# A change to a kernel

A Trainium2 kernel in Tile for eight cores. Each change is traced through the code before it is run; then its result is given, and at the end why.

## The inputs

From the reference program:

~~~python
D_MODEL = 1024
BATCH = 1
SEQ = 512
DEPTH = 2
D_MIX = D_MODEL
W_GROUP = D_MIX // 4
HEAD_DIM = 64
ROT_DIM = HEAD_DIM // 4
ROPE_THETA = 500000.0
Q_BLOCK = 128
EPS = 1e-6
DSA_HEADS = W_GROUP // HEAD_DIM
IDX_HEADS = 8
IDX_DIM = 32
IDX_ROT = IDX_DIM // 4
DSA_TOPK = 256
NSA_HEADS = W_GROUP // HEAD_DIM
CMP_LEN = 32
CMP_STRIDE = 16
SLC_BLOCK = 64
SLC_TOPN = 16
WINDOW = 512
CONV_WIDTH = 3
POOL_GROUPS = 4
POOL_WINDOWS = (2, 4, 8, 16)
POOL_CH = W_GROUP // POOL_GROUPS
D_IN = sum(w for _, w in IN_SPLITS)
kernel_name = "hybrid_parallel_dsa_nsa_conv_pool"
take_rows = jax.vmap(lambda a, i: a[i])
_drawn_inputs = setup_float32
def setup_float32(seed: int = 0) -> dict:
    key = jax.random.key(0)
    ks = jax.random.split(key, 11)
    f32 = jnp.float32
    x = jax.random.normal(ks[0], (BATCH, SEQ, D_MODEL), f32)
    norm_w = 1.0 + 0.1 * jax.random.normal(ks[1], (DEPTH, D_MODEL), f32)
    w_in = jax.random.normal(ks[2], (DEPTH, D_MODEL, D_IN), f32) * D_MODEL ** -0.5
    w_out = jax.random.normal(ks[3], (DEPTH, D_MIX, D_MODEL), f32) * D_MIX ** -0.5
    conv_w = jax.random.normal(ks[4], (DEPTH, CONV_WIDTH, W_GROUP), f32) * CONV_WIDTH ** -0.5
    pe_cmp = 0.02 * jax.random.normal(ks[5], (DEPTH, CMP_LEN, HEAD_DIM), f32)
    w_cmp_k = jax.random.normal(ks[6], (DEPTH, CMP_LEN * HEAD_DIM, HEAD_DIM), f32) * (CMP_LEN * HEAD_DIM) ** -0.5
    w_cmp_v = jax.random.normal(ks[7], (DEPTH, CMP_LEN * HEAD_DIM, HEAD_DIM), f32) * (CMP_LEN * HEAD_DIM) ** -0.5
    pool_w = jax.random.normal(ks[8], (DEPTH, POOL_GROUPS, POOL_CH, POOL_CH), f32) * POOL_CH ** -0.5
    pool_scale = 1.0 + 0.1 * jax.random.normal(ks[9], (DEPTH, W_GROUP), f32)
    final_norm_w = 1.0 + 0.1 * jax.random.normal(ks[10], (D_MODEL,), f32)
    return {"x": x, "norm_w": norm_w, "w_in": w_in, "w_out": w_out, "conv_w": conv_w,
            "pe_cmp": pe_cmp, "w_cmp_k": w_cmp_k, "w_cmp_v": w_cmp_v, "pool_w": pool_w,
            "pool_scale": pool_scale, "final_norm_w": final_norm_w}
def setup_float32(seed=0):
    import zlib
    import numpy as np
    out = dict(_drawn_inputs(seed))
    spreads = {}
    factors = {'pe_cmp': 8.0}
    for name, (base, spread) in spreads.items():
        noise = np.random.default_rng([zlib.crc32(name.encode()), seed]).standard_normal(out[name].shape)
        drawn = base * np.exp(spread * noise) if base else spread * noise
        out[name] = __import__('jax').numpy.asarray(drawn.astype(out[name].dtype))
    for name, factor in factors.items():
        out[name] = (out[name] * factor).astype(out[name].dtype)
    return out
def setup_inputs():
    return {k: jnp.asarray(v).astype(jnp.bfloat16) for k, v in setup_float32(0).items()}
~~~

## The kernel

This version passes the check below. Parts that the changes do not touch are left out, as marked.

~~~python
import ml_dtypes
import numpy as np
import concourse.bass as bass
from concourse.replica_groups import get_cc_xor_peer_info
from concourse import mybir
BF = mybir.dt.bfloat16
F32 = mybir.dt.float32
ALU = mybir.AluOpType
ACT = mybir.ActivationFunctionType
AX = mybir.AxisListType
GROUPS = [list(range(8))]
NEG = -1e30
EPS = 1e-6
DEP = 4
L, D, T = 2, 1024, 512
CMP_N = 31
WINS = (2, 4, 8, 16)
NOSYNC = mybir.DependencyInfo(mybir.DependencyClass.NoSync, mybir.DependencyReason.DATA)
SYNC = mybir.DependencyInfo(mybir.DependencyClass.Sync, mybir.DependencyReason.DATA)
def input_shard_spec():
    return {}
BCOL, FCOL = {}, {}
def _layout(cols, widths):
    off = 0
    for n, w in widths:
        cols[n] = (off, off + w)
        off += w
    return off
NB0 = _layout(BCOL, [("ident", 128), ("ones", 128)])
NB = NB0 + _layout({}, [])
_b = dict(BCOL)
_off = NB0
for _n, _w in (("eq16", 16), ("ind", 4), ("cml", 256), ("et", 64), ("cmpm", 64), ("E", 384), ("perm", 64)):
    BCOL[_n] = (_off, _off + _w)
    _off += _w
NB = _off
NF = _layout(FCOL, [("cs", 48), ("ccos", 32), ("csin", 32), ("winv", 4), ("swap", 128), ("corr", 128), ("pair", 128)])
def _tables():
    q, j = np.meshgrid(np.arange(4), np.arange(16), indexing="ij")
    f32 = np.zeros((8, 128, NF), np.float32)
    b16 = np.zeros((8, 128, NB), np.float32)
    keys = np.arange(512)
    def cs(pos, half):
        inv = 500000.0 ** (-np.arange(half, dtype=np.float32) / np.float32(half))
        ang = pos.astype(np.float32)[:, None] * inv[None, :].astype(np.float32)
        c, s = np.cos(ang), np.sin(ang)
        return np.concatenate([c, c], 1), np.concatenate([-s, s], 1)
    eye = np.eye(128, dtype=np.float32)
    lanes = np.arange(128)
    def put(tab, cols, c, name, off, val, rows=slice(None)):
        a = cols[name][0] + off
        tab[c, rows, a : a + val.shape[-1]] = val
    for c in range(8):
        t = (128 * q + 16 * c + j).reshape(-1)
        c8, s8 = cs(t, 8)
        c4, s4 = cs(t, 4)
        put(f32, FCOL, c, "cs", 0, np.concatenate([c8, s8, c4, s4], 1), slice(0, 64))
        cc, sc = cs(16 * np.arange(32) + 31, 8)
        put(f32, FCOL, c, "ccos", 0, np.concatenate([cc.T, np.ones((48, 32))], 0), slice(0, 64))
        put(f32, FCOL, c, "csin", 0, np.concatenate([sc.T, np.zeros((48, 32))], 0), slice(0, 64))
        perm = np.zeros((64, 64))
        for i in range(16):
            perm[(i + 8) % 16, i] = 1
        put(b16, BCOL, c, "perm", 0, perm, slice(0, 64))
        for ch in range(2):
            lo, hi = WINS[2 * ch], WINS[2 * ch + 1]
            win = np.where(lanes < 64, lo, hi).astype(np.float32)
            put(f32, FCOL, c, "winv", 2 * ch, (1.0 / win)[:, None])
            put(f32, FCOL, c, "winv", 2 * ch + 1, np.where(lanes < 64, 0.0, 1.0 / win)[:, None])
            put(f32, FCOL, c, "corr", 64 * ch, win[:, None] / np.minimum(t[None, :] + 1, win[:, None]))
        put(f32, FCOL, c, "swap", 0, eye[(lanes + 64) % 128])
        put(f32, FCOL, c, "pair", 0, (lanes[:, None] % 64 == lanes[None, :] % 64) / 1024.0)
        put(b16, BCOL, c, "ident", 0, eye)
        put(b16, BCOL, c, "ones", 0, np.full((128, 128), 1.0 / 1024))
        r64 = np.arange(64)
        put(b16, BCOL, c, "eq16", 0, (r64[:, None] % 16 == np.arange(16)[None, :]) / 16.0, slice(0, 64))
        put(b16, BCOL, c, "ind", 0, (r64[:, None] // 16 == np.arange(4)[None, :]) * 1.0, slice(0, 64))
        for half in range(2):
            ks = keys[256 * half : 256 * half + 256]
            put(b16, BCOL, c, "cml", 0, np.where(ks[None, :] <= t[:, None], 0, NEG), slice(64 * half, 64 * half + 64))
        for par in range(2):
            put(b16, BCOL, c, "et", 32 * par, (np.arange(32)[None, :] == lanes[:, None] % 16 + 16 * par) * 1.0)
        for tl in range(2):
            rows = t[32 * tl : 32 * tl + 32]
            n = np.arange(32)
            ok = (16 * n[None, :] + 31 <= rows[:, None]) & (n[None, :] < CMP_N)
            put(b16, BCOL, c, "cmpm", 32 * tl, np.tile(np.where(ok, 0, NEG), (4, 1)))
        for e, (tl, half) in enumerate(((0, 0), (1, 0), (1, 1))):
            base = 64 * half + 32 * tl
            m = np.zeros((128, 128))
            for h in range(4):
                for r in range(32):
                    m[base + r, 32 * h + r] = 1
            put(b16, BCOL, c, "E", 128 * e, m)
    return f32, b16.astype(ml_dtypes.bfloat16)
def bc(ap, axis, n):
    v = ap.unsqueeze(axis)
    shape = list(v.shape)
    shape[axis] = n
    return v.to_broadcast(shape)
class Planner:
    def __init__(self):
        self.events, self.now, self.held, self.freed, self.urgent = {}, 0.0, set(), {}, set()
    def mark(self, name):
        self.events[name] = self.now
    def unlock(self, name):
        self.held.remove(name)
        self.freed[name] = self.now
    def run(self, streams, keep_warm):
        free = {}
        live = [[0.0, rank, g, next(g, None)] for rank, g in enumerate(streams)]
        while True:
            best = None
            for st in live:
# ... lines 115 to 129 left out
                else:
                    start = max(st[0], free.get(want[0], 0.0))
                key = (start - (0.5 if st[1] in self.urgent else 0.0), st[1])
                if best is None or key < best[0]:
                    best = (key, st, start)
# ... lines 135 to 152 left out
def kernel(tc, ins, outs):
    nc = tc.nc
    out = outs[0]
    pid = nc.partition_id()
    tf, tb16 = _tables()
    f32_dram = nc.inline_tensor(tf)
    b16a_dram = nc.inline_tensor(np.ascontiguousarray(tb16[0, :, :NB0]))
    b16b_dram = nc.inline_tensor(np.ascontiguousarray(tb16[:, :, NB0:]))
    with (
        tc.sbuf_pool(name="sb", bufs=1) as sb,
        tc.psum_pool(name="ps", bufs=1) as ps,
    ):
        def S(shape, dt, name, tag=None, bufs=1):
            return sb.tile(shape, dt, name=name, tag=tag or name.split("_")[0], bufs=bufs)
        def P(shape, dt, name, tag, bufs):
            return ps.tile(shape, dt, name=name, tag=tag, bufs=bufs)
        V, A, G, M = nc.vector, nc.scalar, nc.gpsimd, nc.tensor
        dma = nc.sync.dma_start
        A.preload_act_table_set("natural_log_exp_and_others")
        epsc = S([128, 1], F32, "epsc")
# ... lines 173 to 175 left out
        def after(d, *on):
            for o in on:
                tc.add_manual_dep(d.ins, o.ins.name, SYNC, reason="paced load")
        def behind(i, *on):
            for o in on:
                tc.add_manual_dep(i.ins, o.ins.name, NOSYNC, reason="issue order")
            return i
# ... lines 183 to 189 left out
        for l in range(L):
            wi_.append(S([128, 8, 3380], BF, f"win{l}"))
            wo.append(S([128, 8, 1024], BF, f"wo{l}"))
            pw.append(S([128, 2, 128], BF, f"pw{l}"))
            wc.append(S([128, 4, 128], BF, f"wc{l}"))
            G.memset(wc[l][:], 0.0)
        vrow2 = S([16, 128], BF, "vrow2")
# ... lines 197 to 201 left out
        for q in range(4):
            (nc.scalar, nc.sync)[q % 2].dma_start(out=xr[16 * q : 16 * q + 16, :], in_=xv[q, bass.ds(pid, 1)].rearrange("o j d -> (o j) d"))
        A.dma_start(out=vrow2[0:12, :], in_=ins["conv_w"].rearrange("l j (c p) -> (l j c) p", p=128))
        A.dma_start(out=vrow2[12:16, :], in_=ins["pool_scale"].rearrange("l (c p) -> (l c) p", p=128))
        bulk = []
        def load(dst, src, *on):
            d = dma(out=dst, in_=src)
            if len(bulk) >= DEP:
                after(d, bulk[-DEP])
                behind(d, bulk[-1])
            after(d, *on)
            bulk.append(d)
        def load_w(l, a, b, *on):
            st = (4 if b - a > 300 else 8) // (2 if on else 1)
            for k in range(0, 8, st):
                load(wi_[l][:, k : k + st, a:b], wv[l][:, k : k + st, a:b], *on)
        load(wi_[0][:, 4:8, 256:680], wv[0][:, 4:8, 256:680])
        dma(out=b16[:, NB0:NB], in_=b16b_dram[bass.ds(pid, 1)].rearrange("o p f -> (o p) f"))
        f32 = S([128, NF], F32, "f32")
        dma(out=f32[:], in_=f32_dram[bass.ds(pid, 1)].rearrange("o p f -> (o p) f"))
        load_w(0, 1192, 1588)
        load_w(0, 936, 1192)
# ... lines 224 to 230 left out
        def load_cmp(l):
            for hf, nm in enumerate(("w_cmp_k", "w_cmp_v")):
                v = ins[nm][l].rearrange("(a c t d) e -> a c d t e", a=2, c=8, t=2)
                for a in range(2):
                    dma(out=wc[l][64 * hf : 64 * hf + 64, 2 * a : 2 * a + 2, 64 * hf : 64 * hf + 64],
                        in_=v[a, bass.ds(pid, 1)].rearrange("o d t e -> (o d) t e"))
        def B(name, off=0, n=None):
            a, b = BCOL[name]
            return b16[:, a + off : (b if n is None else a + off + n)]
        def F(name, off=0, n=None):
            a, b = FCOL[name]
            return f32[:, a + off : (b if n is None else a + off + n)]
        ident, ones = B("ident"), B("ones")
        E = {(0, 0): B("E", 0, 128), (1, 0): B("E", 128, 128), (1, 1): B("E", 256, 128)}
        cml = B("cml")
        def keep_warm(n, tag="mmB"):
            if n > 0:
                d = P([128, 512], F32, f"warm{len(warmed)}", tag, 2 if tag == "S" else 1)
                warmed.append(d)
                for _ in range(n):
                    M.matmul(d[:, 0:256], lhsT=ident, rhs=b16[:, 0:256], start=True, stop=True)
# ... lines 252 to 265 left out
        def vec_table():
            vps2 = P([128, 16], BF, "vps2", "big", 1)
            M.transpose(vps2[:], vrow2[:], ident[0:16, 0:16])
            V.tensor_copy(vec[:], vps2[:])
        def tap_tables(l):
            cdg[l] = S([128, 6, 128], BF, f"cdg{l}")
            for i in range(6):
                V.tensor_scalar(out=cdg[l][:, i, :], in0=ident, scalar1=vec[:, 6 * l + i : 6 * l + i + 1], scalar2=None, op0=ALU.mult)
        def pe_table():
            pps = P([128, 64], BF, "pps", "big", 1)
            M.transpose(pps[:], perow[:], ident[0:64, 0:64])
            A.copy(peT[:], pps[:])
            G.tensor_copy(pesel[:], peT[:].rearrange("p (a j) -> p a j", j=16)[:, :, bass.ds(2 * pid, 2)])
        def pool_tables(l):
            pwf[l] = S([128, 2, 128], BF, f"pwf{l}")
            pwu[l] = S([128, 2, 128], BF, f"pwu{l}")
            for ch in range(2):
                G.tensor_scalar(out=pwf[l][:, ch, :], in0=pw[l][:, ch, :], scalar1=F("winv", 2 * ch, 1), scalar2=None, op0=ALU.mult)
                G.tensor_scalar(out=pwu[l][:, ch, :], in0=pw[l][:, ch, :], scalar1=F("winv", 2 * ch + 1, 1), scalar2=None, op0=ALU.mult)
        def rope(dst, src, c2, s2, H, half, rows, name, parts=None, eng=None):
            eng = eng or V
            m1 = S([rows, H, 2 * half], F32, f"m1{name}")
            m2 = S([rows, H, 2, half], F32, f"m2{name}")
            eng.tensor_tensor(out=m1[:], in0=src, in1=bc(c2, 1, H), op=ALU.mult)
            for i in range(2):
                eng.tensor_tensor(out=m2[:, :, i, :], in0=src[:, :, half * (1 - i) : half * (1 - i) + half],
                                in1=bc(s2[:, half * i : half * i + half], 1, H), op=ALU.mult)
            m2v = m2[:].rearrange("p h a d -> p h (a d)")
            for d, lo, hi in parts or ((dst, 0, H),):
                i = eng.tensor_tensor(out=d, in0=m1[:, lo:hi], in1=m2v[:, lo:hi], op=ALU.add)
            return i
        def gather(dst, src, pat, tag, **kw):
            with tc.collective(replica_groups=GROUPS, shared_outs=[dst], sems=1, stream=tag) as cc:
                cc.remote_dma_broadcast_einops(dst, src, remote_sem=cc.sems[0], repeat=pat, **kw)
                cc.wait_inc(cc.sems[0], 16, acquire=[dst])
        def sigmoid_tail(dst, e, clamped):
            A.activation(out=e, in_=clamped, func=ACT.Exp)
            A.activation(out=e, in_=e, func=ACT.Ln, bias=1.0)
            A.activation(out=dst, in_=e, func=ACT.Exp, scale=-1.0)
        uall = S([128, 33, 64], BF, "uall")
        G.memset(uall[:], 0.0)
        for l in range(L):
            n_ = lambda s: f"{s}_{l}"
            w = wi_[l]
            last = l == L - 1
            ms_ = tc.manual_schedule(engines={mybir.EngineType.PE, mybir.EngineType.Activation, mybir.EngineType.DVE})
            ms_.__enter__()
            xw = S([128, 8, 64], BF, n_("xw"))
            sq = S([128, 8, 64], BF, n_("sq"))
            xsf = xsrc.rearrange("p k r -> p (k r)")
            for k in (0, 4):
                V.tensor_tensor(out=xw[:, k : k + 4], in0=xsrc[:, k : k + 4], in1=bc(nwT[:, 8 * l + k : 8 * l + k + 4], 2, 64), op=ALU.mult)
            A.activation(out=sq[:], in_=xsrc, func=ACT.Square)
            if l == 0:
                vec_table()
            def proj(t, off, lo, hi, start, stop, ks=range(8)):
                for k in ks:
                    M.matmul(t[:, off : off + hi - lo], lhsT=xw[:, k, :], rhs=w[:, k, lo:hi],
                             start=start and k == 0, stop=stop and k == 7)
# ... lines 325 to 342 left out
            def rcopy(dst, src, s=None):
                A.activation(out=dst, in_=src, func=ACT.Copy, scale=r[:] if s is None else s)
            p1 = P([64, 512], F32, n_("p1"), "mmB", 1)
            def proj1(ks):
                for k in ks:
                    for off, lo, hi in ((0, 1192, 1576), (384, 256, 320), (448, 1576, 1588)):
                        M.matmul(p1[:, off : off + hi - lo], lhsT=xw[:, k, :], rhs=w[:, k, lo:hi],
                                 start=k == 0 and off == 0, stop=k == 7 and off == 448)
# ... lines 351 to 367 left out
            kimine = S([32, 64], BF, n_("kimine"))
            kie = V.tensor_tensor(out=kimine[:], in0=kips[:], in1=rb[0:32], op=ALU.mult)
            kiall = S([32, 8, 64], BF, n_("kiall"))
            gather(kiall[:], kimine[:], "R p f -> S p R f", "i")
# ... lines 372 to 374 left out
            X = S([64, 8, 16], BF, n_("X"))
            V.tensor_tensor(out=X[:], in0=bc(p0[:, 352:360], 2, 16), in1=bc(B("eq16")[0:64], 1, 8), op=ALU.mult)
            V.tensor_scalar(out=csr[:, 0:32], in0=F("cs", 0, 32)[0:64], scalar1=r[:], scalar2=None, op0=ALU.mult)
            qips = P([32, 8, 64], BF, n_("qips"), "big", 1)
            if last:
                proj1(range(2, 5))
            for h in range(8):
                M.transpose(qips[:, h, :], itok[:, h, :], ident[0:64, 0:64])
            qiT = S([32, 4, 8, 16], BF, n_("qiT"))
            V.tensor_copy(qiT[:], qips[:].rearrange("p h (q r) -> p q h r", q=4))
            wps = P([128, 4], F32, n_("wps"), "tp", 1)
            M.matmul(wps[:], lhsT=X[:].rearrange("p h r -> p (h r)"), rhs=B("ind")[0:64], start=True, stop=True)
            wcol = S([128, 4], F32, n_("wcol"))
            V.tensor_copy(wcol[:], wps[:])
            wsel = S([128, 4, 32], BF, n_("wsel"))
            for q in (3, 2, 1):
                wse = G.tensor_scalar(out=wsel[:, q, :], in0=B("et", 32 * (q % 2), 32), scalar1=wcol[:, q : q + 1], scalar2=None, op0=ALU.mult)
            if not last:
                tap_tables(0)
                tap_tables(1)
            proj1(range(5 if last else 0, 8))
            V.tensor_tensor(out=hT[:], in0=xw[:], in1=bc(rb[:], 1, 8), op=ALU.mult)
            scw = P([128, 256], F32, n_("scw"), "oT", 1)
            scp = scw[:]
            for ln in range(0, 128, 32):
                M.matmul(scp[ln : ln + 32, :], lhsT=ident[:, ln : ln + 32], rhs=cml, start=True, stop=ln == 64,
                         tile_position=(0, ln))
            xhi = S([128, 512], BF, n_("xhi"))
            xlo = S([128, 512], BF, n_("xlo")) if last else None
            A.copy(xhi[:], xsf)
            if last:
                xres = S([128, 512], F32, n_("xres"))
                A.copy(xres[:], xsf)
            p2 = P([64, 512], F32, n_("p2"), "mmA", 1)
            ktok = S([64, 384], BF, n_("ktok"))
            G.memset(ktok[:, 192:256], 0.0)
            k3 = p1[:, 128:512].rearrange("p (h d) -> p h d", d=128)
            kt3 = ktok[:, 0:192].rearrange("p (h d) -> p h d", d=64)
            rope(kt3[:, :, 0:16], k3[:, :, 0:16], csr[:, 0:16], csr[:, 16:32], 3, 8, 64, n_("k"))
            def ktok_rest():
                rcopy(kt3[:, :, 16:64], k3[:, :, 16:64])
                rcopy(ktok[:, 256:384], p1[:, 0:128])
            gcl = S([64, 12], F32, n_("gcl"))
            kiq = kiall[:].rearrange("p r (q j) -> p q r j", j=16)
            lgs = {}
            for q in (3, 2, 1):
                nk = 128 * (q + 1)
                lgs[q] = P([128, 512], F32, n_(f"lg{q}"), *(("tp", 1) if q == 1 else ("S", 2)))
                M.matmul(lgs[q][:, 0:nk], lhsT=qiT[:, q].rearrange("p h r -> p (h r)"), rhs=kiq[:, 0 : q + 1], start=True, stop=True)
            for q in (3, 2, 1):
                nk = 128 * (q + 1)
                rl = S([128, 512], BF, n_(f"rl{q}"), "rl", 3)
                if q != 2:
                    A.activation(out=rl[:, 0:nk], in_=lgs[q][:, 0:nk], func=ACT.Relu)
                else:
                    V.tensor_scalar(out=rl[:, 0:nk], in0=lgs[q][:, 0:nk], scalar1=0.0, scalar2=None, op0=ALU.max)
                for half in range(2 if q > 1 else 1):
                    ln = 64 * half + 32 * (q // 2)
                    n = min(nk - 256 * half, 256)
                    M.matmul(scp[ln : ln + 32, 0:n], lhsT=wsel[:, q, :], rhs=rl[:, 256 * half : 256 * half + n],
                             start=False, stop=q == 1 or q == 2, tile_position=(0, ln))
            ktok_rest()
            kps = P([128, 3, 64], BF, n_("kps"), "big", 1)
            for s in range(3):
                M.transpose(kps[:, s, :], ktok[:, 128 * s : 128 * s + 128], ident[0:64, 0:64])
            kmine = S([128, 192], BF, n_("kmine"))
            A.copy(kmine[:], kps[:].rearrange("p s t -> p (s t)"))
            rcopy(vtok[:, 64:192].rearrange("p (s d) -> p s d", d=64), k3[:, 0:2, 64:128])
            A.activation(out=gcl[:], in_=p1[:, 448:460], func=ACT.Copy, scale=r8[:, 1:2])
            G.tensor_scalar(out=gcl[:], in0=gcl[:], scalar1=80.0, scalar2=None, op0=ALU.min)
            if l == 0:
                pe_table()
            kall = S([128, 8, 192], BF, n_("kall"))
            vall = S([128, 4, 192], BF, n_("vall"))
            gather(kall[:], kmine[:], "R p f -> S p R f", "k")
            gather(vall[:], vtok[:], "R (q j) f -> S (R j) q f", "v", sizes={"q": 4})
            if last:
                behind(G.tensor_tensor(out=xlo[:], in0=xres[:], in1=xhi[:], op=ALU.subtract), wse)
            sc = S([128, 256], F32, n_("sc"))
            def keysT(lo, hi, s, nq):
                return kall[lo:hi, :, 64 * s : 64 * s + 64].rearrange("p r (q j) -> p q r j", j=16)[:, 0:nq]
            if last:
                for k in (4, 6):
                    load(wi_[1][:, k : k + 2, 1844:2356], wv[1][:, k : k + 2, 1844:2356], kie)
            for a, b in (((0, 256),) if l == 0 else ()) + ((1844, 2356), (2356, 2868), (2868, 3380), (1588, 1844), (680, 936))[l:]:
                load_w(l, a, b, kie)
                if l == 0 and a in (1844, 680):
                    load_cmp(a == 680)
            def load_out(*on):
                for a in (4, 6, 2, 0):
                    load(wo[l][:, a : a + 2], ins["w_out"][l, 128 * a : 128 * a + 256].rearrange("(k p) n -> p k n", p=128), *on)
            if not last:
                load_out()
            if l == 0:
                for a, b in ((256, 680), (1192, 1588), (936, 1192), (0, 256)):
                    load_w(1, a, b)
                load(wi_[1][:, 0:4, 1844:2356], wv[1][:, 0:4, 1844:2356])
            pool_tables(l)
            if last:
                fnw2 = S([128, 512], BF, "fnw2")
            plan = Planner()
            plan.urgent |= {3, 4}
            mark, unlock = plan.mark, plan.unlock
            at = (dict(q=0.8, kv=6.0, cd1=4.0, cd2=7.8, cd3=11.0, g0=13.0, wo=18.0) if l == 0
                  else dict(q=0.3, kv=4.6, cd1=0.5, cd2=3.6, cd3=8.3, g0=11.6, wo=17.0))
            selb = S([128, 256], BF, n_("selb"))
            def th_sel():
                srt = S([128, 128], F32, n_("srt"))
                sw = S([128, 128], F32, n_("sw"))
                mg = S([128, 128], F32, n_("mg"))
                thr = S([128, 1], F32, n_("thr"))
                CUT = 96
                wk = [S([128, 256], F32, n_("wk0")), S([128, 256], F32, n_("wk1"))]
                cur = scw
                for i in range(16):
                    yield "D", 0.335
                    V.max(out=srt[:, 8 * i : 8 * i + 8], in_=cur[:])
                    if i < 15:
                        yield "D", 0.335
                        V.match_replace(out=wk[i % 2][:], in_to_replace=srt[:, 8 * i : 8 * i + 8], in_values=cur[:], imm_value=-3e38)
                        cur = wk[i % 2]
                    if 8 * i + 8 == CUT:
                        for lo in (0, 64):
                            yield "P", 0.3
                            G.tensor_copy(sw[lo : lo + 64, 0:CUT], srt[64 - lo : 128 - lo, 0:CUT])
                    if i == 14:
                        yield "D", 0.2
                        V.tensor_tensor(out=mg[:, 128 - CUT : CUT], in0=srt[:, 128 - CUT : CUT], in1=sw[:, 128 - CUT : CUT][:, ::-1], op=ALU.max)
                    if i == 0:
                        yield "A", 0.3
                        A.copy(sc[:], scw[:])
                        mark("scw")
                for lo in (0, 64):
                    yield "D", 0.08
                    V.tensor_copy(sw[lo : lo + 64, CUT:128], srt[64 - lo : 128 - lo, CUT:128])
                yield "D", 0.1
                V.tensor_tensor(out=mg[:, CUT:128], in0=srt[:, CUT:128], in1=sw[:, 0 : 128 - CUT][:, ::-1], op=ALU.max)
                yield "D", 0.1
                V.tensor_tensor(out=mg[:, 0 : 128 - CUT], in0=srt[:, 0 : 128 - CUT], in1=sw[:, CUT:128][:, ::-1], op=ALU.max)
                yield "D", 0.2
                V.tensor_reduce(out=thr[:], in_=mg[:], axis=AX.X, op=ALU.min)
                yield "D", 0.26
                V.tensor_scalar(out=selb[:], in0=sc[:], scalar1=thr[:], scalar2=NEG, op0=ALU.is_lt, op1=ALU.mult)
                mark("selb")
            qaT = S([64, 2, 4, 32], BF, n_("qaT"))
            qbT = S([128, 2, 4, 32], BF, n_("qbT"))
            gcol = S([128, 2, 3], F32, n_("gcol"))
            def th_q():
                plan.held.add("mmA")
                q8 = p2[:].rearrange("p (h d) -> p h d", d=64)
                qq = S([64, 8, 64], BF, n_("qq"))
                qrot = S([64, 8, 16], F32, n_("qrot"))
                yield "at", at["q"]
                yield "PE", 1.2
                proj(p2, 256, 936, 1192, True, False)
                yield "PE", 1.2
                proj(p2, 0, 0, 256, False, True)
                yield "A", 0.22
                rcopy(qrot[:], q8[:, :, 0:16], r8[:, 0:1])
                yield "A", 0.45
                rcopy(qq[:, :, 16:64], q8[:, :, 16:64], r8[:, 0:1])
                unlock("mmA")
                yield "P", 1.5
                rope(qq[:, :, 0:16], qrot[:], F("cs", 0, 16)[0:64], F("cs", 16, 16)[0:64], 8, 8, 64, n_("q"), eng=G)
                yield "lock", "tp"
                yield "PE", 0.6
                qps = P([128, 8, 64], BF, n_("qps"), "tp", 1)
                for h in range(8):
                    for half in range(2 if h >= 4 else 1):
                        M.transpose(qps[64 * half : 64 * half + 64, h, :], qq[:, h, :], ident[0:64, 0:64])
                yield "A", 0.26
                A.copy(qbT[:], qps[:, 4:8].rearrange("p h (t r) -> p t h r", t=2))
                mark("qb")
                gsg = S([64, 12], BF, n_("gsg"))
                ge = S([64, 12], F32, n_("ge"))
                yield "A", 0.3
                sigmoid_tail(gsg[:], ge[:], gcl[:])
                yield "A", 0.26
                A.copy(qaT[:], qps[0:64, 0:4].rearrange("p h (t r) -> p t h r", t=2))
                mark("qa")
                unlock("tp")
                yield "lock", "tp"
                yield "PE", 0.2
                gps = P([128, 2, 3], F32, n_("gps"), "tp", 1)
                for t in range(2):
                    for h in range(4):
                        M.matmul(gps[32 * h : 32 * h + 32, t, :], lhsT=ident[0:64, 32 * t : 32 * t + 32],
                                 rhs=gsg[:, 3 * h : 3 * h + 3], start=True, stop=True)
                yield "A", 0.06
                A.copy(gcol[:], gps[:])
                mark("gcol")
                unlock("tp")
            kcT = S([64, 32], BF, n_("kcT"))
            vct = S([32, 64], BF, n_("vct"))
            def th_cmp():
                yield "at", at["kv"]
                kk = S([128, 2, 2, 32], BF, n_("kk"))
                kn = kall[:, :, 128:192].rearrange("p r (q j) -> p j q r", j=16)
                for a in range(2):
                    yield "P", 0.42
                    for t in range(2):
                        G.tensor_tensor(out=kk[:, a, t].rearrange("p (q r) -> p q r", r=8),
                                        in0=kn[:, bass.ds(2 * pid + t, 1)].rearrange("p o q r -> p (o q) r"),
                                        in1=pesel[:, 2 * l + a, t : t + 1].unsqueeze(2).to_broadcast([128, 4, 8]), op=ALU.add)
                yield "lock", "oT"
# ... lines 580 to 607 left out
                yield "P", 0.2
                G.tensor_tensor(out=km[:, 0, :], in0=cT[0:64, :], in1=F("ccos")[0:64], op=ALU.mult)
                yield "D", 0.1
                V.tensor_tensor(out=km[:, 1, :], in0=kr, in1=F("csin")[0:64], op=ALU.mult)
                yield "P", 0.2
                G.tensor_tensor(out=kcT[:], in0=km[:, 0, :], in1=km[:, 1, :], op=ALU.add)
# ... lines 614 to 618 left out
            def projT(dst, i, c0, first, fin):
                for k in range(8):
                    M.matmul(dst[:, i, :], lhsT=w[:, k, c0 : c0 + 128], rhs=hT[:, k, :], start=first and k == 0, stop=fin and k == 7)
# ... lines 622 to 624 left out
            def th_gates(part, cols, when):
# ... lines 626 to 646 left out
                yield "P", 0.6
                G.tensor_tensor(out=sg[:, s4], in0=gt[:, s4], in1=gx[:, s4], op=ALU.mult)
                mark("sg%d" % part)
            mixC = S([128, 2, 64], BF, n_("mixC"))
            mixD = S([128, 2, 64], BF, n_("mixD"))
            def th_cd():
# ... lines 653 to 669 left out
                for ch in range(2):
                    yield "P", 0.28
                    G.tensor_tensor(out=uv[:, ch], in0=qj(ccx[:, 0:2])[:, ch], in1=qj(ccx[:, 2:4])[:, ch], op=ALU.mult)
                    yield "P", 0.18
                    ue = G.tensor_copy(uv[:, 2 + ch], qj(ccx[:, 4:6])[:, ch])
# ... lines 675 to 687 left out
                yield "A", 0.3
                A.copy(ext[:, :, :, 0:16], uh[:, bass.ds(pid, 1)].rearrange("p o s q j -> p (o s) q j"))
                yield "lock", "tp"
                pd = P([128, 6, 64], F32, n_("pd"), "tp", 1)
                mm = []
                for ch in range(2):
                    for j in range(3):
                        mm.append((ch, cdg[l][:, 2 * j + ch, :], ext[:, ch, :, 14 + j : 30 + j]))
                    for s in range(WINS[2 * ch + 1]):
                        lw = pwf[l] if s < WINS[2 * ch] else pwu[l]
                        mm.append((2 + ch, lw[:, ch, :], ext[:, 2 + ch, :, 16 - s : 32 - s]))
                    mm.append((4 + ch, pw[l][:, ch, :], ext[:, 2 + ch, :, 16:32]))
                for i, (o, lt, rh) in enumerate(mm):
                    if i % 14 == 0:
# ... lines 702 to 706 left out
                yield "P", 0.4
                G.tensor_tensor(out=t1[:], in0=ccx[:, 6:8], in1=sg[:, 4:6], op=ALU.mult)
                yield "D", 0.2
                V.tensor_tensor(out=mixC[:], in0=pd[:, 0:2], in1=t1[:], op=ALU.mult)
                mark("mixC")
                yield "D", 0.2
                V.tensor_tensor(out=t2[:], in0=pd[:, 2:4], in1=F("corr").rearrange("p (c r) -> p c r", c=2), op=ALU.mult)
                yield "D", 0.2
                V.tensor_tensor(out=t2[:], in0=t2[:], in1=pd[:, 4:6], op=ALU.subtract)
                for ch in range(2):
                    yield "D", 0.13
                    V.scalar_tensor_tensor(out=mixD[:, ch, :], in0=t2[:, ch, :], scalar=vec[:, 12 + 2 * l + ch : 13 + 2 * l + ch],
                                           in1=sg[:, 6 + ch, :], op0=ALU.mult, op1=ALU.mult)
                mark("mixD")
                unlock("tp")
            def causal(t, mr):
                return [(256 * h, 256, E[(t, h)], mr) for h in range(t + 1)]
            def branch(nm, t, lhsT, rhs, nk, masks, gate, v, acc, late=None):
# ... lines 725 to 736 left out
                V.tensor_reduce(out=nb[:], in_=sp[:, 0:nk], axis=AX.X, op=ALU.max, negate=True)
                pr = S([128, nk], BF, n_(f"pr{nm}"), "pra" if late else "pr", 2)
                sm = S([128, 1], F32, n_(f"sm{nm}"))
                yield "A", 0.25 + 0.41 * nk / 512
                A.activation(out=pr[:], in_=sp[:, 0:nk], func=ACT.Exp, bias=nb[:], accum_out=sm[:])
                mark("exp" + nm)
                rc = S([128, 1], F32, n_(f"rc{nm}"))
# ... lines 744 to 746 left out
                if late:
                    yield "D", 0.16
                    V.tensor_scalar(out=dg[:], in0=ident, scalar1=rc[:], scalar2=None, op0=ALU.mult)
                else:
                    yield "on", "gcol"
                    yield "P", 0.42
                    G.tensor_scalar(out=dg[:], in0=ident, scalar1=rc[:], scalar2=gate, op0=ALU.mult, op1=ALU.mult)
                nch = nk // 128
                yield "lock", "mmA"
                pt = P([128, 4, 128], F32, n_(f"pt{nm}"), "mmA", 1)
                yield "PE", 0.1 * nch
                for c in range(nch):
                    M.matmul(pt[:, c, :], lhsT=pr[:, 128 * c : 128 * c + 128], rhs=dg[:], start=True, stop=True)
                pb = S([128, nch, 128], BF, n_(f"pb{nm}"), "pb", 2)
                yield "A", 0.05 + 0.43 * nch / 4
# ... lines 762 to 770 left out
                else:
                    yield from bankB()
                yield "PE", 0.1 * nch
                for c in range(nch):
                    pv_into(acc, v(c), pb[:, c, :], t)
            def pv_into(acc, v, pb, t):
                acc[1] += 1
                pv = pb.rearrange("k (a b r) -> k a b r", a=2, b=2)
                for par in range(2):
                    M.matmul(acc[0][64 * par : 64 * par + 64, :, 32 * t : 32 * t + 32], lhsT=v, rhs=pv[:, :, par, :],
                             start=acc[1] == 1, stop=acc[1] == acc[2])
                if acc[1] == acc[2]:
                    mark(acc[3])
            def bankB():
                if accB[0] is None:
                    accB[0] = "asked"
                    yield "lock", "oT"
                    accB[0] = P([128, 2, 64], F32, n_("oB"), "oT", 1)
                    mark("oBbank")
                yield "on", "oBbank"
            def th_c():
# ... lines 792 to 806 left out
                unlock("tp")
                pr = S([128, 2, 32], BF, n_("prc"))
                yield "A", 0.2
                A.activation(out=pr[:], in_=sh[:], func=ACT.Exp)
                sm = S([128, 2], F32, n_("smc"))
                yield "D", 0.1
                V.tensor_reduce(out=sm[:], in_=pr[:], axis=AX.X, op=ALU.add)
                yield "D", 0.07
                V.tensor_scalar(out=sm[:], in0=sm[:], scalar1=1e-30, scalar2=None, op0=ALU.max)
# ... lines 816 to 819 left out
                for t in range(2):
                    yield "P", 0.42
                    G.tensor_scalar(out=dg[:, t], in0=ident, scalar1=sm[:, t : t + 1], scalar2=gcol[:, t, 0:1], op0=ALU.mult, op1=ALU.mult)
                yield "lock", "mmA"
                pt = P([32, 2, 128], F32, n_("ptc"), "mmA", 1)
                yield "PE", 0.2
                for t in range(2):
                    M.matmul(pt[:, t, :], lhsT=pr[:, t, :], rhs=dg[:, t], start=True, stop=True)
                pb = S([32, 2, 128], BF, n_("pbc"))
                yield "A", 0.26
                A.copy(pb[:], pt[:])
                unlock("mmA")
                yield from bankB()
                yield "PE", 0.2
                for t in range(2):
                    pv_into(accB, vct[:], pb[:, t, :], t)
            mixA = S([128, 2, 64], BF, n_("mixA"))
            mixB = S([128, 2, 64], BF, n_("mixB"))
            accB, accA = [None, 0, 14, "oB"], [None, 0, 6, "oA"]
            qs = lambda b, t: qbT[b : b + 64, t]
            slc = lambda t: branch(f"s{t}", t, qs(0, t), keysT(0, 64, 0, 2 * t + 2), 256 * (t + 1), causal(t, cml), gcol[:, t, 1:2],
                                   lambda c: vall[:, c, 64:128], accB)
            win = lambda t: branch(f"w{t}", t, qs(64, t), keysT(64, 128, 0, 2 * t + 2), 256 * (t + 1), causal(t, cml), gcol[:, t, 2:3],
                                   lambda c: vall[:, c, 128:192], accB)
            dsa = lambda t: branch(f"a{t}", t, qaT[:, t], keysT(0, 64, 1, 2 * t + 2), 256 * (t + 1), causal(t, cml), None,
                                   lambda c: vall[:, c, 0:64], accA, late=causal(t, selb[:]))
            def th_lane(first):
                yield "at", at["kv"]
                yield "on", "qb"
                yield from first(0)
                yield from first(1)
            def th_dsa(t):
                yield "on", "exp%s1" % "sw"[t]
                yield "on", "qa"
                yield from dsa(t)
            def th_mixB():
                yield "on", "oB"
                yield "on", "sg0"
                yield "D", 0.2
                V.tensor_tensor(out=mixB[:], in0=accB[0][:], in1=sg[:, 0:2], op=ALU.mult)
                mark("mixB")
            xob = [None]
            def oproj(c, mix, fin):
                if last:
                    for h in range(2):
                        M.matmul(xob[0][64 * h : 64 * h + 64, :], lhsT=mix, rhs=wo[l][:, c, 512 * h : 512 * h + 512],
                                 start=False, stop=fin, tile_position=(0, 64 * h))
                else:
                    for d in range(8):
                        M.matmul(xob[0][:, 64 * d : 64 * d + 64], lhsT=wo[l][:, c, 128 * d : 128 * d + 128], rhs=mix,
                                 start=False, stop=fin and d == 7)
            def th_out():
                xob[0] = P([128, 512], F32, n_("xo"), "xo", 1)
                yield "PE", 0.6
                if last:
                    for i, part in enumerate((xhi, xlo)):
                        for k in range(8):
                            h = k // 4
                            M.matmul(xob[0][64 * h : 64 * h + 64, 128 * (k % 4) : 128 * (k % 4) + 128], lhsT=part[:, 64 * k : 64 * k + 64],
                                     rhs=ident, start=i == 0 and k % 4 == 0, stop=False, tile_position=(0, 64 * h))
                else:
                    M.matmul(xob[0][:], lhsT=ident, rhs=xhi[:], start=True, stop=False)
                mark("xo")
            def th_part(need, cs, mix):
                yield "at", at["wo"]
                yield "on", "xo"
                yield "on", need
                for c in cs:
                    yield "PE", 0.26
                    oproj(c, mix[:, c % 2, :], False)
                mark("o" + need)
            def th_last():
                yield "on", "oA"
                yield "on", "sg0"
                yield "D", 0.2
                V.tensor_tensor(out=mixA[:], in0=accA[0][:], in1=sg[:, 2:4], op=ALU.mult)
                for need in ("mixC", "mixD", "mixB"):
                    yield "on", "o" + need
                yield "PE", 0.5
                for c in range(2):
                    oproj(c, mixA[:, c, :], c == 1)
            plan.run([th_sel(), th_q(), th_cmp(), th_dsa(0), th_dsa(1), th_lane(slc), th_lane(win), th_c(), th_cd(), th_gates(1, [2612, 2740, 3124, 3252], "cd3"), th_gates(0, [1588, 1716, 680, 808], "g0"), th_mixB(), th_out(), th_part("mixC", (4, 5), mixC), th_part("mixD", (6, 7), mixD), th_part("mixB", (2, 3), mixB), th_last()], keep_warm)
            ms_.__exit__(None, None, None)
            xo = xob[0]
            xsrc = xo[:].rearrange("p (k r) -> p k r", k=8)
        sqf = S([128, 512], BF, "sqf", "sq")
        ss = S([128, 1], F32, "ss")
        A.activation(out=sqf[:], in_=xo[:], func=ACT.Square, accum_out=ss[:])
        msf = P([128, 1], F32, "msf", "tp", 1)
        M.matmul(msf[:], lhsT=F("pair"), rhs=ss[:], start=True, stop=True)
        rf = S([128, 1], F32, "rf")
        A.activation(out=rf[:], in_=msf[:], func=ACT.Ln, bias=epsc[:])
        A.activation(out=rf[:], in_=rf[:], func=ACT.Exp, scale=-0.5)
        xf = S([128, 512], F32, "xf", "xres")
        V.tensor_tensor(out=xf[:], in0=xo[:], in1=fnw2[:], op=ALU.mult)
        ov = out.rearrange("b (q r j) (h f) -> h q j (b r) f", q=4, r=8, h=2)
        yall = S([128, 8, 512], BF, "yall", "win0")
        ys = []
        for i in range(2):
            ys.append(S([128, 256], BF, f"y{i}", "pr", 2))
            V.tensor_scalar(out=ys[i][:], in0=xf[:, 256 * i : 256 * i + 256], scalar1=rf[:], scalar2=None, op0=ALU.mult)
        with tc.collective(replica_groups=GROUPS, shared_outs=[yall[:]], sems=1, stream="y") as cc:
            for arm in tc.SwitchCoreId([mybir.EngineType.Pool, mybir.EngineType.SP, mybir.EngineType.Activation], n=128):
                rank = arm.logical % 8
                to = get_cc_xor_peer_info(arm.logical, rank, node_id_4=arm.node_id_4)
                for i in range(2):
                    cc.remote_dma(yall[:, rank, 256 * i : 256 * i + 256], ys[i][:], remote_sem=cc.sems[0],
                                  pid=to.peer_pid, routing_id=to.peer_routing_id, dma_engine_mask=to.peer_dma_mask)
                if rank == 0:
                    peers = [get_cc_xor_peer_info(arm.logical + s, s, node_id_4=arm.node_id_4) for s in range(8)]
                    cc.wait_inc(cc.sems[0], 2 * sum(p.peer_dma_mask.bit_count() for p in peers), acquire=[yall[:]])
                    for h in range(2):
                        for q in range(4):
                            (nc.sync, nc.scalar)[q % 2].dma_start(out=ov[h, q], in_=yall[64 * h + 16 * q : 64 * h + 16 * q + 16])
~~~

## The check

Each version is built for the chip and then run in the instruction-level simulator with its race detector on. The run must end, and the outputs must be finite and agree with the reference within bounds. A version can fail by a data race, a semaphore race, a deadlock, NaN or inf, wrong values, a read of memory that it has not written, or a refusal by the build. The simulator fills memory that was never written with NaN and refuses most reads of bytes that still belong to an earlier tile. Tile gives a tile its slot at its first write; tiles of one tag take their slots in the order in which the code first writes them, while other ready work may be reordered; a deadlock over slots is found when the kernel is built.

## Change 1, to the kernel above

~~~diff
--- before.py
+++ after.py
@@ -919,7 +919,7 @@
             ys.append(S([128, 256], BF, f"y{i}", "pr", 2))
             V.tensor_scalar(out=ys[i][:], in0=xf[:, 256 * i : 256 * i + 256], scalar1=rf[:], scalar2=None, op0=ALU.mult)
         with tc.collective(replica_groups=GROUPS, shared_outs=[yall[:]], sems=1, stream="y") as cc:
-            for arm in tc.SwitchCoreId([mybir.EngineType.Pool, mybir.EngineType.SP, mybir.EngineType.Activation], n=128):
+            for arm in tc.SwitchCoreId([mybir.EngineType.Pool], n=128):
                 rank = arm.logical % 8
                 to = get_cc_xor_peer_info(arm.logical, rank, node_id_4=arm.node_id_4)
                 for i in range(2):
@@ -928,6 +928,6 @@
                 if rank == 0:
                     peers = [get_cc_xor_peer_info(arm.logical + s, s, node_id_4=arm.node_id_4) for s in range(8)]
                     cc.wait_inc(cc.sems[0], 2 * sum(p.peer_dma_mask.bit_count() for p in peers), acquire=[yall[:]])
-                    for h in range(2):
-                        for q in range(4):
-                            (nc.sync, nc.scalar)[q % 2].dma_start(out=ov[h, q], in_=yall[64 * h + 16 * q : 64 * h + 16 * q + 16])
+        for h in range(2):
+            for q in range(4):
+                (nc.sync, nc.scalar)[q % 2].dma_start(out=ov[h, q], in_=yall[64 * h + 16 * q : 64 * h + 16 * q + 16])
~~~

### Trace

1. The diff in order.
   - Hunk 1: the engine list of `tc.SwitchCoreId` shrinks from Pool, SP, Activation to Pool. The sends of `ys[i]` and the `wait_inc` stay in the arms.
   - Hunk 2: the eight `dma_start(out=ov[h, q], in_=yall[...])` leave `if rank == 0`, the arm loop and the `with`. They read `yall` (tag "win0") and write `out` in DRAM on the SP and Activation queues. No shape, pool tag or count changes.

2. Who needs SP and Activation in the arms? Per arm there are two `cc.remote_dma` calls and, for rank 0, one `cc.wait_inc`. The plain DMAs on `nc.sync` and `nc.scalar` were the only instructions there that named those engines. `gather` uses the same kind of collective calls with no engine named. With the eight DMAs gone, nothing visible in the arm names an engine outside Pool, so the shorter list fits the new body.

3. Where do the sends land? `rank = arm.logical % 8` and `to = get_cc_xor_peer_info(arm.logical, rank, ...)`. By its name the helper takes the XOR of the core and the rank.
   - Logical 0: rank 0, peer 0.
   - Logical 3: rank 3, peer 3 ^ 3 = 0.
   - Logical 7: rank 7, peer 0.

   For logical 11, rank 3, the peer is 8, first of its group. All eight cores therefore write `yall[:, rank, ...]` on the rank-0 core; the wait, present only under `if rank == 0`, agrees. Nothing is addressed to `yall` on ranks 1 to 7.

4. Semaphore on rank 0: each sender issues two DMAs, i = 0 and 1, and the wait counts `2 * sum(p.peer_dma_mask.bit_count() for p in peers)` over s = 0..7. That is unchanged. Ranks 1 to 7 receive no increments and have no wait. No semaphore race arises from the edit.

5. Does rank 0 still order its stores behind the wait? `wait_inc(..., acquire=[yall[:]])` stands in the Pool arm and the collective lists `shared_outs=[yall[:]]`. The stores follow the `with`, as the consumers of `kall` follow `gather`; Tile tracks the accesses of `yall` and puts the SP and Activation queues behind the collective. The Trainium skill's DMA page says that only the full increment shows that the data landed, and rank 0 waits for all senders. On rank 0, `ov[h, q]` is [16, 8, 512] and `yall[64h+16q : +16]` is [16, 8, 512]: first trip h=0,q=0 rows 0-15; middle h=0,q=3 rows 48-63; last h=1,q=3 rows 112-127. Rank 0 is correct.

6. What do ranks 1 to 7 read now? The loop `for h in range(2): for q in range(4):` no longer has a guard, and every core runs the same code outside the arms. On core 3 the first store reads `yall[0:16]`, 8 x 512 BF = 8192 bytes per partition. Question: who wrote those bytes under the name `yall` on core 3? Its two sends write core 0's memory. No memset of `yall` is printed, and no other write to it exists.

7. What lies in the slot? `yall = S([128, 8, 512], BF, "yall", "win0")` has one buffer, shared with `win0`, [128, 8, 3380] BF, 54080 bytes per partition. The first 8192 bytes hold `wi_[0]` rows k = 0 (6760 bytes) and part of k = 1, loaded for layer 0. So core 3 reads weights that belong to the earlier tile. The simulator refuses such a read. The `shared_outs` declaration lets the build accept the read, since for Tile the collective writes `yall`, but on cores 1 to 7 no data arrives.

8. What would follow if that read were let through? Cores 1 to 7 would store layer-0 weights to `out`. If `out` is one DRAM tensor for all cores, that is an unordered write beside rank 0's; if private, it is junk in an output that only rank 0 used to fill. The weights are finite, so NaN is not the expected symptom.

9. Neighbours: `ys` tags, `xf` and the norm tail are untouched, and no space is added.

10. Weighing: rank 0 remains right and the arms remain legal. On every schedule seven cores read `yall` bytes that were written only as `win0`, before any store can complete. This precedes any clash over `out`. The forecast is a refused read of another tile's data, with a wrong or racing output as the less likely form.

Verdict before the run: it reads memory that it has not written, or goes out of bounds (chance of passing: 13 in 100).

### Result

The version read memory that it had not written, or went out of bounds.

~~~text
concourse.bass_interp.WorkerFailure: Worker process crashed during simulation: 3 (exit code 1), 4 (exit code 1), 6 (exit code 1), 7 (exit code 1), 8 (exit code 1)
Worker 3 raised RuntimeError: Attempt to read data for sbuf tensor yall_1867 (id: 260) accessed memory that's potentially conflicting with
- win0_118 (line 166, id: 11)
(The other workers' errors are in this exception's `raised`, and on stderr.)
~~~

## Trying a fix

Steps 6 and 7 found this fault. In the message, worker 3 reads `yall_1867` (id 260) where `win0_118` (id 11) still owns the bytes. The dropped `if rank == 0` set it off. The stores need a rank guard of their own, outside the Pool arms.

~~~diff
--- before.py
+++ after.py
@@ -929,5 +929,7 @@
                     peers = [get_cc_xor_peer_info(arm.logical + s, s, node_id_4=arm.node_id_4) for s in range(8)]
                     cc.wait_inc(cc.sems[0], 2 * sum(p.peer_dma_mask.bit_count() for p in peers), acquire=[yall[:]])
-        for h in range(2):
-            for q in range(4):
-                (nc.sync, nc.scalar)[q % 2].dma_start(out=ov[h, q], in_=yall[64 * h + 16 * q : 64 * h + 16 * q + 16])
+        for arm in tc.SwitchCoreId([mybir.EngineType.SP, mybir.EngineType.Activation], n=128):
+            if arm.logical % 8 == 0:
+                for h in range(2):
+                    for q in range(4):
+                        (nc.sync, nc.scalar)[q % 2].dma_start(out=ov[h, q], in_=yall[64 * h + 16 * q : 64 * h + 16 * q + 16])
~~~

Only the core that receives `yall` now reads it and writes `out`. Its stores come after the first join, so they wait for the largest count over the arms, which is the full count of rank 0. The first switch stays on Pool alone, and no tile is added. The new risk is the second switch: most of its arms are empty, and it branches on SP and Activation without Pool. The original switch already branched on both engines, so a pass is likelier. Chance of passing: 78 in 100.

The patched version passed the check.

The run confirms that a rank guard around the stores ends the refusal, and that a second `tc.SwitchCoreId` on SP and Activation with mostly empty arms builds; the patched version was not run on a chip. The patch cures the fault: seven cores no longer read `yall`. It keeps the Pool-only arms and the stores after the join, and gives up only stores free of any switch. It does not test the guard apart from that switch.

## Why change 1 failed

The simulator refuses most reads of an SBUF tile on a core where its own copy has not been written; here only the sends write `yall`, and all of them go to the rank-0 core. Before the change the `rank == 0` arm held both the announced wait and the stores, so the one core that all eight senders write was also the only reader.

The count does not protect the others: after the arms, the join pads the other arms up to rank 0's total, so their stores are released without data. That rule is a settled fact; the refusal is the message's.

The code shown makes no such check itself: without the simulator's refusal, seven cores would store layer-0 weights to `out` (not run). Whether those stores reach the compared result depends on how `out` is held, which is not printed.

The trace in hindsight. The forecast was right. Steps 6 and 7 decided it. The 8192 bytes of `yall` (8 x 512 x 2) lie over 6760 of k = 0 and 1432 of k = 1.

Step 4 is false in "have no wait": the moved stores follow the join, so on ranks 1 to 7 they wait for the largest count, which the join pads. In the patched version only rank 0's arms hold stores.

Step 3 rests on the helper's name, step 7's "lets the build accept" on a guess. The run failed on the read of `yall`, as step 10 forecast, and the printed message names no clash over `out`; it does not say whether rank 0 had stored by then, and the other workers' errors are not printed. It lists five workers, which neither confirms nor refutes step 10's seven.

To carry over. When reads of a gathered buffer move out of a per-rank guard, check for each core that the sends really write its copy; a count padded at the join releases a reader without delivering data.
